# A change to a kernel

A Trainium2 kernel in Tile for eight cores. Each change is traced through the code before it is run; then its result is given, and at the end why.

## The inputs

From the reference program:

~~~python
D_MODEL = 2048
BATCH = 1
SEQ = 256
DEPTH = 1
SWA_Q_HEADS = 16
SWA_KV_HEADS = 2
SWA_HEAD_DIM = 64
SWA_WINDOW = 128
GDN_HEADS = 4
GDN_HEAD_DIM = 128
GDN_CONV = 4
GDN_CHUNK = 64
N_MEM = 256
XA_HEADS = 4
XA_HEAD_DIM = 128
D_FF = 4 * D_MODEL
N_BRANCH = 3
RMS_EPS = 1e-6
L2_EPS = 1e-6
SWA_Q_W = SWA_Q_HEADS * SWA_HEAD_DIM
SWA_KV_W = SWA_KV_HEADS * SWA_HEAD_DIM
GDN_W = GDN_HEADS * GDN_HEAD_DIM
XA_W = XA_HEADS * XA_HEAD_DIM
IN_SPLITS = (SWA_Q_W, SWA_KV_W, SWA_KV_W, 3 * GDN_W, GDN_HEADS, GDN_HEADS, GDN_W, XA_W, N_BRANCH * D_MODEL)
IN_WIDTH = sum(IN_SPLITS)
kernel_name = 'hybrid_swa_sink_gdn_memxattn_relu2_block'
_drawn_inputs = setup_float32
def setup_float32(seed: int = 0) -> dict:
    key = jax.random.key(0)
    ks = jax.random.split(key, 20)
    f32 = jnp.float32
    L, D = DEPTH, D_MODEL
    def nrm(k, shape, scale):
        return jax.random.normal(k, shape, f32) * scale
    x = nrm(ks[0], (BATCH, SEQ, D), 1.0)
    mem = nrm(ks[1], (BATCH, N_MEM, D), 1.0)
    g_mix = 1.0 + nrm(ks[2], (L, D), 0.02)
    w_in = nrm(ks[3], (L, D, IN_WIDTH), D ** -0.5)
    sinks = nrm(ks[4], (L, SWA_Q_HEADS), 0.5)
    conv_w = nrm(ks[5], (L, GDN_CONV, 3 * GDN_W), GDN_CONV ** -0.5)
    a_log = jnp.log(jax.random.uniform(ks[6], (L, GDN_HEADS), f32, 1.0, 16.0))
    dt = jnp.exp(jax.random.uniform(ks[7], (L, GDN_HEADS), f32, math.log(1e-3), math.log(1e-1)))
    dt_bias = dt + jnp.log(-jnp.expm1(-dt))
    gdn_norm_w = 1.0 + nrm(ks[8], (L, GDN_HEAD_DIM), 0.02)
    g_mem = 1.0 + nrm(ks[9], (L, D), 0.02)
    w_mem_kv = nrm(ks[10], (L, D, 2 * XA_W), D ** -0.5)
    w_swa_up = nrm(ks[11], (L, SWA_Q_W, D), SWA_Q_W ** -0.5)
    w_gdn_up = nrm(ks[12], (L, GDN_W, D), GDN_W ** -0.5)
    w_xa_up = nrm(ks[13], (L, XA_W, D), XA_W ** -0.5)
    w_out = nrm(ks[14], (L, D, D), D ** -0.5)
    g_mlp = 1.0 + nrm(ks[15], (L, D), 0.02)
    w_mlp_in = nrm(ks[16], (L, D, D_FF), D ** -0.5)
    w_mlp_out = nrm(ks[17], (L, D_FF, D), D_FF ** -0.5)
    g_final = 1.0 + nrm(ks[18], (D,), 0.02)
    return {'x': x, 'mem': mem, 'g_mix': g_mix, 'w_in': w_in, 'sinks': sinks, 'conv_w': conv_w,
            'a_log': a_log, 'dt_bias': dt_bias, 'gdn_norm_w': gdn_norm_w, 'g_mem': g_mem,
            'w_mem_kv': w_mem_kv, 'w_swa_up': w_swa_up, 'w_gdn_up': w_gdn_up, 'w_xa_up': w_xa_up,
            'w_out': w_out, 'g_mlp': g_mlp, 'w_mlp_in': w_mlp_in, 'w_mlp_out': w_mlp_out,
            'g_final': g_final}
def setup_float32(seed=0):
    import zlib
    import numpy as np
    out = dict(_drawn_inputs(seed))
    spreads = {}
    factors = {'g_mix': 4.746,
     'sinks': 200.0,
     'gdn_norm_w': 23.003,
     'g_mem': 36.314,
     'g_mlp': 13.191,
     'g_final': 22.861}
    for name, (base, spread) in spreads.items():
        noise = np.random.default_rng([zlib.crc32(name.encode()), seed]).standard_normal(out[name].shape)
        drawn = base * np.exp(spread * noise) if base else spread * noise
        out[name] = __import__('jax').numpy.asarray(drawn.astype(out[name].dtype))
    for name, factor in factors.items():
        out[name] = (out[name] * factor).astype(out[name].dtype)
    return out
def setup_inputs():
    return {k: jnp.asarray(v).astype(jnp.bfloat16) for k, v in setup_float32(0).items()}
~~~

## The kernel

This version passes the check below. Parts that the changes do not touch are left out, as marked.

~~~python
import numpy as np
import ml_dtypes
import concourse.bass as bass
from concourse import mybir
from concourse.kernels.custom_comms.mesh import tile_mesh_einops_device
BF = mybir.dt.bfloat16
F32 = mybir.dt.float32
F32R = mybir.dt.float32r
OP = mybir.AluOpType
AF = mybir.ActivationFunctionType
GROUPS = [list(range(8))]
EPS = 1e-6
NW = 15
DEPTH = 3
def input_shard_spec():
    return {"w_mem_kv": (None, None, ("core_a", "core_b", "hbm"))}
def _consts():
    i = np.arange(128)
    part, free = i[:, None], i[None, :]
    ident = (part == free)
    kj = np.arange(256)[None, :]
    band = (kj > part) & (kj <= part + 128)
# ... lines 23 to 30 left out
def kernel(tc, ins, outs):
    nc = tc.nc
    V, S, T, G, Y = nc.vector, nc.scalar, nc.tensor, nc.gpsimd, nc.sync
    pid = nc.partition_id()
# ... lines 35 to 42 left out
    DEP = mybir.DependencyInfo(mybir.DependencyClass.Sync, mybir.DependencyReason.DATA)
    es = ExitStack()
    with es:
        P0 = es.enter_context(tc.sbuf_pool(name="persist", bufs=1))
        PW = es.enter_context(tc.sbuf_pool(name="wide", bufs=NW))
        pt_cm = tc.sbuf_pool(name="temps", bufs=1)
        PT = pt_cm.__enter__()
        PS = es.enter_context(tc.psum_pool(name="psum", bufs=1))
        def ps_mm(shape, name, dt=F32):
            return PS.tile(shape, dt, name=name, tag="mm", bufs=3)
        def ps_w(shape, name, dt=F32):
            return PS.tile(shape, dt, name=name, tag="w", bufs=1)
        def ps_g(shape, name, dt=F32):
            return PS.tile(shape, dt, name=name, tag="g", bufs=2)
        def ps_t(shape, name, dt=BF):
            return PS.tile(shape, dt, name=name, tag="t", bufs=2)
        def wide(name, dt=BF):
            n = 4096 if dt == BF else 2048
            return PW.tile([128, n], dt, name=name, tag="w8")
        def act(o, i, f, **kw):
            return S.activation(o, i, f, **kw)
        def stt(o, a, s, b, op0, op1, **kw):
            return V.scalar_tensor_tensor(o, a, s, b, op0, op1, **kw)
        def exchange(o, i, name, **kw):
            tile_mesh_einops_device(tc, o, i, replica_groups=GROUPS, stream=name, **kw)
        bulk_q = []
        def bulk(o, i, bounded=True):
            d = Y.dma_start(out=o, in_=i)
            if bounded and len(bulk_q) >= DEPTH:
                tc.add_manual_dep(d.ins, bulk_q[-DEPTH].ins.name, DEP, reason="bounded loads in flight")
            bulk_q.append(d)
            return d
        def pk(n, w=128):
            return pack[:, 128 * n:128 * n + w]
        ident = P0.tile([128, 128], BF, name="ident")
        xt_w = wide("xt")
        xt = [xt_w[:, 2048 * h:2048 * h + 2048] for h in range(2)]
        vrow = P0.tile([16, 128], BF, name="vrow")
        vrow2 = P0.tile([16, 128], BF, name="vrow2")
# ... lines 82 to 92 left out
        G.dma_start(out=vrow2[12:13], in_=ins["gdn_norm_w"][0:1])
        G.dma_start(out=vrow2[13:15], in_=ins["g_mlp"][0, bass.ds(pid * 256, 256)].rearrange("(k p) -> k p", p=128))
        adt = P0.tile([128, 2], BF, name="adt")
        G.dma_start(out=adt[:, 0:1], in_=ins["a_log"][0:1, bass.ds(j2, 1)].broadcast_to([128, 1]))
        G.dma_start(out=adt[:, 1:2], in_=ins["dt_bias"][0:1, bass.ds(j2, 1)].broadcast_to([128, 1]))
        sinkb = P0.tile([128, 2], BF, name="sinkb")
        G.dma_start(out=sinkb[:], in_=ins["sinks"][0:1, bass.ds(pid * 2, 2)].broadcast_to([128, 2]))
        gmem = P0.tile([128, 16], BF, name="gmem")
        G.dma_start(out=gmem[:], in_=ins["g_mem"][0].rearrange("(p k) -> p k", k=16))
        wab = P0.tile([128, 16, 8], BF, name="wab")
        Y.dma_start(out=wab[:], in_=w_in[:, :, 2816:2824])
        pack = P0.tile([128, 7 * 128 + 384], BF, name="pack")
# ... lines 105 to 110 left out
        wkv8, wqc = wx[:, 0], wx[:, 1]
        wgate0 = wide("wgate0")[:].rearrange("p (k n) -> p k n", k=16)
        def load_gate(b, t):
            return [bulk(t[:, 8 * c:8 * c + 8], w_in[:, 8 * c:8 * c + 8, bass.ds(3848 + 2048 * b + pid * 256, 256)])
                    for c in range(2)]
# ... lines 116 to 118 left out
        gs = PT.tile([128, 8, 132], BF, name="gs")
        G.memset(gs[:], 0.0)
        onesf = P0.tile([128, 128], F32, name="onesf")
        G.memset(onesf[:], 1.0)
        onesr = P0.tile([128, 128], F32R, name="onesr")
        G.tensor_copy(onesr[:], onesf[:])
        identf = P0.tile([128, 128], F32, name="identf")
        G.tensor_copy(identf[:], ident[:])
        upf = P0.tile([128, 128], F32, name="upf")
        G.tensor_copy(upf[:], pk(0))
        upr = P0.tile([128, 128], F32R, name="upr")
        G.tensor_copy(upr[:], pk(0))
        identr = P0.tile([128, 128], F32R, name="identr")
        G.tensor_copy(identr[:], ident[:])
        epsc = P0.tile([128, 2], F32, name="epsc")
        V.memset(epsc[:, 0:1], EPS)
        V.memset(epsc[:, 1:2], 4 * EPS)
        hmask = P0.tile([128, 2], F32, name="hmask")
        V.memset(hmask[:], 0.0)
        V.memset(hmask[:, bass.ds(hh, 1)], 1.0)
        ss = P0.tile([128, 4], F32, name="ss")
        rs = P0.tile([128, 4], F32, name="rs")
        kvr = wide("kvr", F32)[:].rearrange("p (r f) -> p r f", r=8)
        junk, junk2 = [kvr.rearrange("p r f -> p (r f)")[:, 1024 * i:1024 * i + 1024].bitcast(BF) for i in range(2)]
        def rstd(o, i, n):
            act(o, i, AF.Ln, scale=1.0 / n, bias=epsc[:, 0:1])
            act(o, o, AF.Exp, scale=-0.5)
        rbc = P0.tile([128, 2, 256], F32, name="rbc")
        vec = P0.tile([128, 48], F32, name="vec")
        xg = wide("xg")[:].rearrange("p (k n) -> p k n", k=16)
        xr = [wide(f"xr{q}", F32R)[:].rearrange("p (k n) -> p k n", k=8) for q in range(2)]
        def rowbcast(which, scale):
            p = ps_t([128, 2, 128], f"prb{which}", F32)
            d = P0.tile([128, 2, 128], F32R, name=f"diag{which}")
            for h in range(2):
                V.tensor_scalar(d[:, h], identf[:], scale[:, h:h + 1], None, OP.mult)
                T.matmul(p[:, h], onesr[:], d[:, h], start=True, stop=True)
            V.tensor_copy(rbc[:, which], p[:].rearrange("p h f -> p (h f)"))
        mt_t = {}
        wkvf = wide("wkvf", F32R)[:].rearrange("p (k n) -> p k n", k=16)
        wqcf = wide("wqcf", F32R)[:].rearrange("p (k n) -> p k n", k=16)
        mr = [wide(f"mr{q}", F32R)[:].rearrange("p (k n) -> p k n", k=8) for q in range(2)]
        ET = mybir.EngineType
        with tc.manual_schedule(engines={ET.PE, ET.DVE, ET.Activation}):
            dg = PT.tile([128, 12, 128], BF, name="dg")
            warm = P0.tile([128, 512], BF, name="warm")
# ... lines 165 to 169 left out
            T.transpose(vps[:, 0:16], vrow[:], ident[0:16, 0:16])
            V.tensor_copy(vec[:, 0:16], vps[:, 0:16])
            act(junk, xt[0], AF.Square, accum_out=ss[:, 0:1])
            act(junk, xt[1], AF.Square, accum_out=ss[:, 1:2])
            rstd(rs[:, 0:2], ss[:, 0:2], 2048)
            xtp = {}
            for q, h in ((0, 0), (1, 0), (0, 1), (1, 1)):
                p = xtp[q, h] = (ps_w if (q, h) == (1, 1) else ps_mm)([128, 8, 128], f"xtp{h}{q}", BF)
                for k in range(8):
                    T.transpose(p[:, k], xt[h][:, 128 * (8 * q + k):128 * (8 * q + k) + 128], ident[:])
            for q in range(2):
                for h in range(2):
                    V.tensor_tensor(xg[:, 8 * q:8 * q + 8, 128 * h:128 * h + 128], xtp[q, h][:],
                                    vec[:, 8 * q:8 * q + 8].unsqueeze(2).broadcast_to([128, 8, 128]), OP.mult)
                    last_act = S.copy(xr[q][:, :, 128 * h:128 * h + 128], xtp[q, h][:])
            diag0 = P0.tile([128, 2, 128], F32R, name="diag0")
# ... lines 186 to 188 left out
            for q in range(2):
                for hl in range(2):
                    for k in range(8 * q, 8 * q + 8):
                        T.matmul(pg[hl][:], wg[:, k, 128 * hl:128 * hl + 128], xg[:, k], start=k == 0, stop=k == 15)
                    if (q, hl) == (1, 0):
                        prb0 = ps_t([128, 2, 128], "prb0", F32)
                        for h in range(2):
                            T.matmul(prb0[:, h], onesr[:], diag0[:, h], start=True, stop=True)
                        vps2 = ps_t([128, 48], "vps2", BF)
                        T.transpose(vps2[:, 0:15], vrow2[0:15], ident[0:15, 0:15])
            V.tensor_copy(rbc[:, 0], prb0[:].rearrange("p h f -> p (h f)"))
# ... lines 200 to 202 left out
            last_dve = V.tensor_copy(gs[:, 4:8], gs[:, 0:4])
            S.copy(vec[:, 32:47], vps2[:, 0:15])
            for c in range(4):
                act(dg[:, c], ident[:], AF.Copy, scale=vec[:, 32 + c:33 + c])
            for c in range(10, 12):
                G.tensor_scalar(dg[:, c], ident[:], vec[:, 32 + c:33 + c], None, OP.mult)
            pab = ps_t([128, 2, 8], "pab", F32)
            for h in range(2):
                for k in range(16):
                    last_pe = T.matmul(pab[:, h], xg[:, k, 128 * h:128 * h + 128], wab[:, k], start=k == 0, stop=k == 15)
        gr = PT.tile([128, 8, 132], BF, name="gr")
        exchange(gr[:], gs[:], "a2a", rearrange="R p S f -> S p R f")
        wgate = [wgate0] + [wide(f"wgate{b}")[:].rearrange("p (k n) -> p k n", k=16) for b in range(1, 3)]
        d = bulk(wsq[:, 8:16], w_in[:, 8:16, bass.ds(pid * 128, 128)])
        tc.add_manual_dep(d.ins, last_dve.ins.name, DEP, reason="behind the exchange")
        bulk(wskv[:, :, 0:64], w_in[:, :, bass.ds(1024 + g4 * 64, 64)])
        bulk(wskv[:, :, 64:128], w_in[:, :, bass.ds(1152 + g4 * 64, 64)])
        bulk(wkv8, ins["w_mem_kv"][0].rearrange("(p k) n -> p k n", k=16))
        load_gate(0, wgate0)
        bulk(wqc, w_in[:, :, bass.ds(3336 + j2 * 128, 128)])
        load_gate(1, wgate[1])
        load_gate(2, wgate[2])
        xo = P0.tile([128, 2, 256], BF, name="xo")
        for h in range(2):
            G.dma_start(out=xo[:, h], in_=ins["x"][0, 128 * h:128 * h + 128, bass.ds(pid * 256, 256)])
        wup = wide("wup")[:].rearrange("p (k n) -> p k n", k=16)
        kv = lambda n: ins[n][0].rearrange("(k p) n -> p k n", p=128)
        bulk(wup[:, 0:8], kv("w_swa_up")[:, :, bass.ds(pid * 256, 256)])
        bulk(wup[:, 12:16], kv("w_xa_up")[:, :, bass.ds(pid * 256, 256)])
        bulk(wup[:, 8:12], kv("w_gdn_up")[:, :, bass.ds(pid * 256, 256)])
        wout = wide("wout")[:].rearrange("p (k n) -> p k n", k=16)
        def fold(wd, wsrc, gv):
            for c in range(4):
                G.tensor_tensor(wd[:, 4 * c:4 * c + 4], wsrc[:, 4 * c:4 * c + 4],
                                gv[:, 4 * c:4 * c + 4].unsqueeze(2).broadcast_to([128, 4, 128]), OP.mult)
        queue, pend, bg = deque(), deque(), deque()
        held = [0]
        ready = set()
        def run(d, most):
            e = 0
            while d and not (d[0][0] == "p" and e) and not (d[0][0] == "e" and e >= most):
                kind, go = d.popleft()
                e += kind == "e"
                go()
        def drain(n=1000, m=None):
            m = n if m is None else m
            if m:
                run(bg, m)
            if n:
                run(pend, n)
            while n >= 1000 and (pend or bg):
                run(bg, n)
                run(pend, n)
        def fill(t, n=0, m=None):
            drain(n, m)
            while t > 0 and queue:
                cost, go = queue.popleft()
                go()
                t -= cost
        def fill_all():
            fill(1e9)
            drain()
        def need(*names):
            while not all(x in ready for x in names):
                if pend or bg:
                    drain(1)
                else:
                    queue.popleft()[1]()
        def later(n, cost, alloc, mm, stages, name=None, dest=None):
            box = []
            def free():
                held[0] -= 1
            def step(k):
                if k == 0:
                    while held[0] >= 2:
                        drain(1)
                    held[0] += 1
                    box.append(alloc())
                mm(box[0], k)
                if k == n - 1:
                    st = stages(box[0])
                    dq = pend if dest is None else dest
                    def first():
                        st[0]()
                        free()
                        if len(st) == 1:
                            ready.add(name)
                    def last():
                        st[-1]()
                        ready.add(name)
                    dq.append(("e", first))
                    dq.extend(("e", f) for f in st[1:-1])
                    if len(st) > 1:
                        dq.append(("e", last))
            for k in range(n):
                queue.append((cost, lambda k=k: step(k)))
        tg = P0.tile([128, 2, 3, 2, 128], BF, name="tg")
        def gate(h, b):
            tk = slice(128 * h, 128 * h + 128)
            def stages(p):
                gt = P0.tile([128, 2, 128], F32, name=f"gt{h}{b}", tag="gt", bufs=3)
                return [lambda: V.tensor_tensor(gt[:], p[:], rbc[:, 0, tk].unsqueeze(1).broadcast_to([128, 2, 128]), OP.mult),
                        lambda: V.tensor_scalar(gt[:], gt[:], -80.0, None, OP.max),
                        lambda: act(gt[:], gt[:], AF.Exp, scale=-1.0),
                        lambda: act(gt[:], gt[:], AF.Ln, bias=1.0),
                        lambda: act(tg[:, h, b], gt[:], AF.Exp, scale=-1.0)]
            later(32, 0.066, lambda: ps_mm([128, 2, 128], f"pgt{h}{b}"),
                  lambda p, n: T.matmul(p[:, n // 16], wgate[b][:, n % 16, 128 * (n // 16):128 * (n // 16) + 128], xg[:, n % 16, tk],
                                        start=n % 16 == 0, stop=n % 16 == 15), stages, f"g{h}{b}")
        order = tc.manual_schedule(engines={ET.PE, ET.DVE, ET.Activation})
        order.__enter__()
        mtp = []
        for q in range(2):
# ... lines 316 to 324 left out
        def mem_copy(q, h, e, eng):
            eng(mr[q][:, 4 * e:4 * e + 4, 128 * h:128 * h + 128], mtp[2 * q + h][:, 4 * e:4 * e + 4])
        abs_ = PT.tile([128, 2, 8], F32, name="abs_")
        for h in range(2):
            V.tensor_scalar(abs_[:, h], pab[:, h], rs[:, h:h + 1], None, OP.mult)
        ab = PT.tile([128, 2], F32, name="ab")
# ... lines 331 to 333 left out
        adf = PT.tile([128, 2], F32, name="adf")
        V.tensor_copy(adf[:], adt[:])
        sc = PT.tile([128, 16], F32, name="sc")
# ... lines 337 to 349 left out
        gB = PT.tile([128, 2, 128], F32R, name="gB")
# ... lines 351 to 359 left out
        kvs = PT.tile([128, 256], F32, name="kvs")
        qc = PT.tile([128, 128], F32, name="qc")
        qT = PT.tile([128, 256], BF, name="qT")
        kvT = PT.tile([128, 256], BF, name="kvT")
# ... lines 364 to 366 left out
        qk4 = PT.tile([128, 4, 132], BF, name="qk4")
# ... lines 368 to 373 left out
        row = PT.tile([128, 257], F32, name="row")
        V.tensor_copy(row[:], pgc[:])
        gc = row[:, 256:257]
        d1 = PT.tile([128, 128], F32, name="d1")
        dT = PT.tile([128, 128], F32, name="dT")
# ... lines 379 to 382 left out
        dTm = PT.tile([128, 128], F32, name="dTm")
        V.tensor_tensor(dTm[:], dT[:], upf[:], OP.mult)
        D4 = PT.tile([128, 4, 128], F32, name="D4")
# ... lines 386 to 391 left out
        th = PT.tile([128, 3, 128], F32, name="th")
# ... lines 393 to 395 left out
        s2 = PT.tile([128, 3, 128], F32, name="s2")
        V.tensor_tensor(s2[:], th[:], cv[:], OP.mult)
        sq = PT.tile([128, 2, 128], F32R, name="sq")
        act(sq[:], s2[:, 0:2], AF.Square)
        e1r = PT.tile([128, 128], F32, name="e1r")
# ... lines 401 to 405 left out
        diag1 = P0.tile([128, 2, 128], F32R, name="diag1")
        box1 = []
        def rstd_mem():
            rstd(rs[:, 2:4], ss[:, 2:4], 2048)
        def diag_mem():
            for h in range(2):
                V.tensor_scalar(diag1[:, h], identf[:], rs[:, 2 + h:3 + h], None, OP.mult)
        def bcast_mem():
            box1.append(ps_t([128, 2, 128], "prb1", F32))
            for h in range(2):
                T.matmul(box1[0][:, h], onesr[:], diag1[:, h], start=True, stop=True)
        for e in range(2):
            mem_copy(1, 0, e, V.tensor_copy)
        kd = PT.tile([128, 256], BF, name="kd")
        vt = PT.tile([128, 2, 64], BF, name="vt")
        wst = PT.tile([128, 6, 4], F32, name="wst")
        sk4 = PT.tile([128, 2, 2], F32, name="sk4")
        skf = sk4[:].rearrange("p a b -> p (a b)")
        sp = PT.tile([128, 2, 384], F32, name="sp")
        spn = PT.tile([128, 2, 384], BF, name="spn")
        spt = PT.tile([128, 6, 128], BF, name="spt")
        sa = PT.tile([128, 384], BF, name="sa")
# ... lines 428 to 430 left out
        def w_kv():
            pkd = tl["kd"] = ps_t([128, 256], "pkd", F32)
            T.matmul(pkd[:], pack[0:64, 6 * 128:7 * 128], kvT[0:64], start=True, stop=True)
            pvt = tl["vt"] = ps_t([128, 2, 128], "pvt")
            for t in range(2):
                T.transpose(pvt[:, t], kvT[:, 128 * t:128 * t + 128], ident[:])
        def w_kvc():
            S.copy(kd[:], tl["kd"][:])
            V.tensor_copy(vt[:], tl["vt"][:, :, 64:128])
            V.tensor_copy(sk4[:], sinkb[:].unsqueeze(1).broadcast_to([128, 2, 2]))
        def w_score(a):
            r = slice(64 * a, 64 * a + 64)
            p = tl["pw", a] = ps_w([128, 384], f"pw{a}")
            T.matmul(p[:], ident[:], mask, start=True, stop=False)
            T.matmul(p[:, 128:384], qT[r, 128:256], kd[r, :], start=False, stop=False)
            T.matmul(p[:, 0:128], qT[r, 0:128], kd[r, 0:128], start=False, stop=True)
        def w_max(a):
            V.tensor_reduce(wst[:, 0, a:a + 1], tl["pw", a][:, 0:128], mybir.AxisListType.X, OP.max)
            V.tensor_reduce(wst[:, 0, 2 + a:3 + a], tl["pw", a][:, 128:384], mybir.AxisListType.X, OP.max)
        def w_stat(a):
            c = slice(a, 4, 2)
            stt(wst[:, 1, c], wst[:, 0, c], 0.125, skf[:, c], OP.mult, OP.max)
            V.tensor_scalar(wst[:, 2, c], wst[:, 1, c], -1.0, None, OP.mult)
            V.tensor_tensor(wst[:, 3, c], skf[:, c], wst[:, 1, c], OP.subtract)
        def w_exp(a):
            for n in range(2):
                i = 2 * n + a
                act(sp[:, a, cs[n]], tl["pw", a][:, cs[n]], AF.Exp, scale=0.125, bias=wst[:, 2, i:i + 1], accum_out=wst[:, 4, i:i + 1])
        def w_den():
            act(wst[:, 3], wst[:, 3], AF.Exp)
            V.tensor_tensor(wst[:, 5], wst[:, 3], wst[:, 4], OP.add)
            V.reciprocal(wst[:, 5], wst[:, 5])
        def w_norm(a, eng):
            for n in range(2):
                i = 2 * n + a
                if eng is S:
                    act(spn[:, a, cs[n]], sp[:, a, cs[n]], AF.Copy, scale=wst[:, 5, i:i + 1])
                else:
                    V.tensor_scalar(spn[:, a, cs[n]], sp[:, a, cs[n]], wst[:, 5, i:i + 1], None, OP.mult)
        def w_tr(a):
            p = tl["pst", a] = ps_t([128, 3, 128], f"pst{a}")
            for t in range(3):
                T.transpose(p[:, t], spn[:, a, 128 * t:128 * t + 128], ident[:])
        def w_trc(a):
            (S.copy if a else V.tensor_copy)(spt[:, 3 * a:3 * a + 3], tl["pst", a][:])
        def w_out():
            pso = tl["pso"] = ps_t([128, 256], "pso", F32)
            for a in range(2):
                r = slice(64 * a, 64 * a + 64)
                T.matmul(pso[r, 0:128], vt[:, 0], spt[:, 3 * a], start=True, stop=True)
                T.matmul(pso[r, 128:256], vt[:, 0], spt[:, 3 * a + 1], start=True, stop=False)
                T.matmul(pso[r, 128:256], vt[:, 1], spt[:, 3 * a + 2], start=False, stop=True)
        def w_send():
            V.tensor_copy(sa[:, 0:256], tl["pso"][:])
        def kvt_done(p):
            V.tensor_tensor(kvT[:], p[:], rbc[:, 0], OP.mult)
            bg.extend([("p", w_kv), ("e", w_kvc), ("p", lambda: w_score(0)), ("e", lambda: w_max(0)), ("e", lambda: w_stat(0)),
                       ("e", lambda: w_exp(0)), ("p", lambda: w_score(1)), ("e", lambda: w_max(1)), ("e", lambda: w_stat(1)),
                       ("e", lambda: w_exp(1)), ("e", w_den), ("e", lambda: w_norm(0, V)), ("e", lambda: w_norm(1, S)),
                       ("p", lambda: w_tr(0)), ("p", lambda: w_tr(1)), ("e", lambda: w_trc(0)), ("e", lambda: w_trc(1)),
                       ("p", w_out), ("e", w_send)])
        gjunk = PT.tile([128, 2, 128], F32, name="gjunk")
        def gram(p, n):
            q, h, k = n // 16, n // 8 % 2, n % 8
            a = mr[q][:, k, 128 * h:128 * h + 128]
            T.matmul(p[:, h, q], a, a, start=k == 0, stop=k == 7)
        def gram_sum(p, h):
            stt(gjunk[:], p[:, h], 1.0, identf[:].unsqueeze(1).broadcast_to([128, 2, 128]), OP.mult, OP.mult,
                accum_out=ss[:, 2 + h:3 + h])
        def gram_done(p):
            gram_sum(p, 0)
            gram_sum(p, 1)
            pend.extendleft(reversed([("e", rstd_mem), ("e", diag_mem), ("p", bcast_mem),
                                      ("e", lambda: V.tensor_copy(rbc[:, 1], box1[0][:].rearrange("p h f -> p (h f)")))]))
        def kv_done(p):
            V.tensor_tensor(kvs[:], p[:], rbc[:, 1], OP.mult)
            exchange(kvr, kvs[:], "kv", repeat="R p f -> S p R f")
            fold(wqcf, wqc, vec)
        fill(0.131 * 8)
        later(32, 0.066, lambda: ps_t([128, 2, 2, 128], "gram", F32), gram, lambda p: [lambda: gram_done(p)], "gram")
        fill(0.066 * 16)
        rest = list(queue)
        queue.clear()
        later(16, 0.131, lambda: ps_mm([128, 256], "pkvs"),
              lambda p, k: T.matmul(p[:], wskv[:, k], xg[:, k], start=k == 0, stop=k == 15),
              lambda p: [lambda: kvt_done(p)], "kvT", bg)
        queue.extend(rest)
        later(16, 0.131, lambda: ps_mm([128, 256], "pmk"),
              lambda p, k: T.matmul(p[:], wkvf[:, k], mr[k // 8][:, k % 8], start=k == 0, stop=k == 15),
              lambda p: [lambda: kv_done(p)], "kv")
        later(16, 0.066, lambda: ps_mm([128, 128], "pqc"),
              lambda p, k: T.matmul(p[:], wqcf[:, k], xr[k // 8][:, k % 8, bass.ds(hh * 128, 128)], start=k == 0, stop=k == 15),
              lambda p: [lambda: V.tensor_tensor(qc[:], p[:], rbc[:, 0, bass.ds(hh * 128, 128)], OP.mult)], "qc")
        gate(0, 0)
        gate(0, 1)
        gate(0, 2)
        gate(1, 0)
# ... lines 528 to 531 left out
        rn = PT.tile([128, 2, 128], F32, name="rn")
        act(rn[:], pss[:], AF.Ln, bias=epsc[:, 0:1])
        act(rn[:], rn[:], AF.Exp, scale=-0.5)
        for e in range(2):
            mem_copy(1, 1, e, S.copy)
        fold(wkvf, wkv8, gmem)
        qkh = PT.tile([128, 2, 128], F32R, name="qkh")
        V.tensor_tensor(qkh[:], s2[:, 0:2], rn[:], OP.mult)
        fill(0.6, 1)
        qh, kh = qkh[:, 0], qkh[:, 1]
        DSC = 128.0 ** -0.5
        pkk = ps_g([128, 2, 128], "pkk")
        T.matmul(pkk[:], kh, qkh[:], start=True, stop=True)
        L4 = PT.tile([128, 4, 128], F32R, name="L4")
        kk = pkk[:, 1].unsqueeze(1).broadcast_to([128, 2, 128])
        V.tensor_tensor(L4[:, 0:2], kk, D4[:, 0:2], OP.mult)
        Q0 = PT.tile([128, 2, 128], F32R, name="Q0")
        V.tensor_tensor(Q0[:], identf[:].unsqueeze(1).broadcast_to([128, 2, 128]), L4[:, 0:2].bitcast(F32), OP.subtract)
        fill(0.6, 2)
        def f32(t):
            return t.bitcast(F32)
        def double(n, A, Q, nf, extra=None):
            pq2 = ps_g([128, 3, 128], f"dq{n}")
            T.matmul(pq2[:, 2], A[:, 0], A[:, 1], start=True, stop=True)
            T.matmul(pq2[:, 0], A[:, 1], Q[:, 0], start=True, stop=True)
            T.matmul(pq2[:, 1], Q[:, 0], A[:, 1], start=True, stop=True)
            b4 = PT.tile([128, 128], F32R, name=f"b4{n}")
            S.copy(b4[:], pq2[:, 2])
            Q1 = PT.tile([128, 2, 128], F32R, name=f"q1{n}")
            V.tensor_tensor(Q1[:], f32(Q[:]), pq2[:, 0:2], OP.add)
            if extra:
                extra()
            fill(nf, 2)
            pq4 = ps_g([128, 2, 128], f"dr{n}")
            T.matmul(pq4[:, 0], b4[:], Q1[:, 0], start=True, stop=True)
            T.matmul(pq4[:, 1], Q1[:, 0], b4[:], start=True, stop=True)
            Q2 = PT.tile([128, 2, 128], F32R, name=f"q2{n}")
            V.tensor_tensor(Q2[:], f32(Q1[:]), pq4[:], OP.add)
            fill(nf, 2)
            return Q2
        ps1 = ps_g([128, 2, 128], "ps1")
        T.matmul(ps1[:, 0], L4[:, 1], L4[:, 0], start=True, stop=True)
        T.matmul(ps1[:, 1], L4[:, 0], L4[:, 1], start=True, stop=True)
        A2 = PT.tile([128, 2, 128], F32R, name="A2")
        S.copy(A2[:], ps1[:])
        V.tensor_tensor(L4[:, 2:4], kk, D4[:, 2:4], OP.mult)
        qkt = PT.tile([128, 128], F32R, name="qkt")
        stt(qkt[:], pkk[:, 0], DSC, dTm[:], OP.mult, OP.mult)
        fill(0.6, 2)
        X8 = double(0, A2, Q0, 0.6)
        ps4 = ps_g([128, 2, 128], "ps4")
        T.matmul(ps4[:, 0], X8[:, 1], L4[:, 2], start=True, stop=True)
        ps4_mm = T.matmul(ps4[:, 1], L4[:, 2], X8[:, 1], start=True, stop=True)
        AB = PT.tile([128, 2, 128], F32R, name="AB")
        S.copy(AB[:], ps4[:])
        fill(0.6, 2)
        pkv = ps_t([128, 2, 128], "pkv", F32)
        T.transpose(pkv[:, 0], s2[:, 2], identf[:])
        T.transpose(pkv[:, 1], f32(kh), identf[:])
        ps5 = ps_g([128, 4, 128], "ps5")
        T.matmul(ps5[:, 2], AB[:, 1], AB[:, 0], start=True, stop=True)
        T.matmul(ps5[:, 3], AB[:, 0], AB[:, 1], start=True, stop=True)
        T.matmul(ps5[:, 0], AB[:, 1], X8[:, 0], start=True, stop=True)
        T.matmul(ps5[:, 1], X8[:, 0], AB[:, 1], start=True, stop=True)
        A2b = PT.tile([128, 2, 128], F32R, name="A2b")
        S.copy(A2b[:], ps5[:, 2:4])
        Q0b = PT.tile([128, 2, 128], F32R, name="Q0b")
        V.tensor_tensor(Q0b[:], f32(X8[:]), ps5[:, 0:2], OP.subtract)
        fill(0.6, 2)
        uwr = PT.tile([128, 2, 128], F32R, name="uwr")
        kdec = PT.tile([128, 128], F32R, name="kdec")
        qd = PT.tile([128, 128], F32, name="qd")
        def kv_scale():
            V.tensor_scalar(uwr[:, 0], pkv[:, 0], beta, None, OP.mult)
            V.tensor_scalar(uwr[:, 1], pkv[:, 1], sc[:, 10:11], None, OP.mult)
            V.tensor_scalar(kdec[:], pkv[:, 1], sc[:, 13:14], None, OP.mult)
            stt(qd[:], f32(qh), DSC, e1r[:], OP.mult, OP.mult)
        zt = PT.tile([128, 128], F32, name="zt")
        act(zt[:], qk4[:, 3, 3:131], AF.Exp, scale=-1.0)
        act(zt[:], zt[:], AF.Ln, bias=1.0)
        act(zt[:], zt[:], AF.Exp, scale=-1.0)
        zs = PT.tile([128, 128], F32, name="zs")
        stt(zs[:], qk4[:, 3, 3:131], vec[:, 44:45], zt[:], OP.mult, OP.mult)
        X = double(1, A2b, Q0b, 0.6, kv_scale)
        ps8 = ps_g([128, 3, 128], "ps8")
        T.matmul(ps8[:, 0], L4[:, 3], X[:, 1], start=True, stop=True)
        T.matmul(ps8[:, 1:3], X[:, 1], uwr[:], start=True, stop=True)
        PTt = PT.tile([128, 128], F32R, name="PTt")
        S.copy(PTt[:], ps8[:, 0])
        w0 = PT.tile([128, 2, 128], F32R, name="w0")
        V.tensor_copy(w0[:], ps8[:, 1:3])
        fill(0.6, 2)
        ps9 = ps_g([128, 2, 128], "ps9")
        T.matmul(ps9[:], PTt[:], w0[:], start=True, stop=True)
        uw = PT.tile([128, 2, 128], F32R, name="uw")
        V.tensor_tensor(uw[:], f32(w0[:]), ps9[:], OP.subtract)
        fill(0.6)
        psl = ps_g([128, 128], "psl")
        T.matmul(psl[:], kdec[:], uw[:, 0], start=True, stop=True)
        ssend = PT.tile([128, 128], BF, name="ssend")
        V.tensor_copy(ssend[:], psl[:])
        srecv = PT.tile([128, 8, 128], BF, name="srecv")
        exchange(srecv[:], ssend[:], "state", repeat="R p f -> S p R f")
        def out_start(po, n):
            osq = PT.tile([128, 128], F32R, name=f"osq{n}")
            act(osq[:], po[:], AF.Square)
            oz = PT.tile([128, 128], F32, name=f"oz{n}")
            V.tensor_tensor(oz[:], po[:], zs[:], OP.mult)
            return osq, oz
        def out_end(osq, oz, n):
            pos = ps_g([128, 128], f"pos{n}")
            pm = T.matmul(pos[:], onesr[:], osq[:], start=True, stop=True)
            orr = PT.tile([128, 128], F32, name=f"orr{n}")
            rstd(orr[:], pos[:], 128)
            V.tensor_tensor(sb[n][:], oz[:], orr[:], OP.mult)
            exchange(gb[n][:], sb[n][:], f"gdn{n}", repeat="R p f -> S p R f")
            return pm
        gb = [P0.tile([128, 8, 128], BF, name=f"gb{h}") for h in range(2)]
        sb = [PT.tile([128, 128], BF, name=f"sb{h}") for h in range(2)]
        po0 = ps_g([128, 128], "po0")
        po0_mm = T.matmul(po0[:], uw[:, 0], qkt[:], start=True, stop=True)
        o0 = out_start(po0, 0)
        pqw = ps_g([128, 128], "pqw")
        T.matmul(pqw[:], uw[:, 1], qkt[:], start=True, stop=True)
        zz = PT.tile([128, 128], F32R, name="zz")
        zz_op = V.tensor_tensor(zz[:], qd[:], pqw[:], OP.subtract)
        kvrf = kvr.rearrange("p r f -> p (r f)")
        mk = PT.tile([128, 256], F32, name="mk")
        mvT = PT.tile([128, 256], F32, name="mvT")
        mv = PT.tile([128, 2, 128], BF, name="mv")
        need("kvT", "qT", "qc", "kv")
        V.tensor_copy(mk[:], kvrf[:, bass.ds(j2 * 256, 256)])
        V.tensor_copy(mvT[:], kvrf[:, bass.ds(j2 * 256 + 1024, 256)])
        fill(0.4, 0, 2)
        psx = ps_g([128, 256], "psx")
        T.matmul(psx[:], qc[:], mk[:], start=True, stop=True)
        pmv = ps_t([128, 2, 128], "pmv", F32)
        for t in range(2):
            T.transpose(pmv[:, t], mvT[:, 128 * t:128 * t + 128], identf[:])
        XS = 128.0 ** -0.5
        xst = PT.tile([128, 4], F32, name="xst")
        V.tensor_reduce(xst[:, 0:1], psx[:], mybir.AxisListType.X, OP.max)
        V.tensor_scalar(xst[:, 1:2], xst[:, 0:1], -XS, None, OP.mult)
        xp = PT.tile([128, 256], F32, name="xp")
        act(xp[:], psx[:], AF.Exp, scale=XS, bias=xst[:, 1:2], accum_out=xst[:, 2:3])
        fill(0.4, 0, 2)
        out_end(*o0, 0)
        V.tensor_copy(mv[:], pmv[:])
        V.reciprocal(xst[:, 3:4], xst[:, 2:3])
        xpn = PT.tile([128, 256], BF, name="xpn")
        V.tensor_scalar(xpn[:], xp[:], xst[:, 3:4], None, OP.mult)
        fill(0.6, 0, 2)
        pxt = ps_g([128, 2, 128], "pxt", BF)
        for t in range(2):
            T.transpose(pxt[:, t], xpn[:, 128 * t:128 * t + 128], ident[:])
        xpt = PT.tile([128, 2, 128], BF, name="xpt")
        V.tensor_copy(xpt[:], pxt[:])
        while bg:
            fill(0.5, 0, 2)
        fill(0.4)
        pxo = ps_g([128, 128], "pxo")
        for t in range(2):
            pxo_mm = T.matmul(pxo[:], mv[:, t], xpt[:, t], start=t == 0, stop=t == 1)
        S.copy(sa[:, 256:384], pxo[:])
        ga = wide("ga")[:, 0:3072].rearrange("p (r f) -> p r f", r=8)
        exchange(ga, sa[:], "attn", repeat="R p f -> S p R f")
        sin = PT.tile([128, 128], F32R, name="sin")
        V.tensor_scalar(sin[:], srecv[:].rearrange("p r f -> p (r f)")[:, bass.ds(j2 * 256, 128)], hmask[:, 1:2], None, OP.mult)
        fill(0.4)
        po = ps_g([128, 128], "po")
        T.matmul(po[:], uw[:, 0], qkt[:], start=True, stop=False)
        T.matmul(po[:], sin[:], zz[:], start=False, stop=True)
        o1 = out_start(po, 1)
        fill(0.5, 2)
        out_end(*o1, 1)
        xres = P0.tile([128, 2, 2, 128], F32, name="xres")
        for h in range(2):
            p = ps_t([128, 2, 128], f"pxr{h}")
            for m in range(2):
                T.transpose(p[:, m], xo[:, h, 128 * m:128 * m + 128], ident[:])
            V.tensor_copy(xres[:, h], p[:])
        drain()
        need("g01", "g02")
        wmi, wmo, rg = [None] * 4, [None] * 4, [None] * 4
        def load(t, c, e, after):
            if t is wout:
                d = bulk(wout[:, 8 * e:8 * e + 8], kv("w_out")[:, 8 * e:8 * e + 8, bass.ds(pid * 256, 256)])
                tc.add_manual_dep(d.ins, after.ins.name, DEP, reason="between exchanges")
                return
            src = kv("w_mlp_in")[:, 8 * e:8 * e + 8, bass.ds(pid * 1024 + 256 * c, 256)] if t is wmi else \
                kv("w_mlp_out")[:, 16 * c + 8 * e:16 * c + 8 * e + 8, bass.ds(pid * 256, 256)]
            d = bulk(t[c][:, 8 * e:8 * e + 8], src, t is wmi)
            tc.add_manual_dep(d.ins, after.ins.name, DEP, reason="between exchanges")
        for t, c in ((wmi, 0), (wmi, 1), (wmi, 2), (rg, 0), (wmi, 3), (wmo, 0), (wmo, 1), (wmo, 2), (wmo, 3), (rg, 1), (rg, 2), (rg, 3)):
            n = "wmi" if t is wmi else "wmo" if t is wmo else "rg"
            t[c] = wide(f"{n}{c}")[:].rearrange("p (k n) -> p k n", k=16)
        pieces = deque([(wout, 0, 0), (wout, 0, 1)])
        pieces.extend((t, c, e) for t in (wmi, wmo) for c in range(4) for e in range(2))
        def load_next(n, after):
            for _ in range(n):
                if pieces:
                    load(*pieces.popleft(), after)
        load_next(4, zz_op)
        gf = P0.tile([128, 256], BF, name="gf")
        bulk(gf[:], ins["g_final"][bass.ds(pid * 256, 256)].unsqueeze(0).broadcast_to([128, 256]))
        load_next(3, pxo_mm)
        gm, hT, g3, hqs = [], [], [], []
        pt_cm.__exit__(None, None, None)
        PL = es.enter_context(tc.sbuf_pool(name="late", bufs=1, reuse_waits="tile"))
        def up(h):
            tk = slice(128 * h, 128 * h + 128)
            ms = PL.tile([128, 2, 128], BF, name=f"ms{h}")
            pa = ps_mm([128, 2, 128], f"pua{h}")
            pc = ps_t([128, 2, 128], f"puc{h}", F32)
            pb = ps_g([128, 2, 128], f"pub{h}")
            for m in range(2):
                c = slice(128 * m, 128 * m + 128)
                for k in range(4):
                    T.matmul(pb[:, m], wup[:, 8 + k, c], gb[h][:, 2 * k + h], start=k == 0, stop=k == 3)
            tb = PL.tile([128, 2, 128], F32, name=f"tb{h}")
            V.tensor_tensor(tb[:], tg[:, h, 1], pb[:], OP.mult)
            for m in range(2):
                c = slice(128 * m, 128 * m + 128)
                for k in range(4):
                    T.matmul(pc[:, m], wup[:, 12 + k, c], ga[:, 2 * k + h, 256:384], start=k == 0, stop=k == 3)
            tcx = PL.tile([128, 2, 128], F32, name=f"tcx{h}")
            V.tensor_tensor(tcx[:], tg[:, h, 2], pc[:], OP.mult)
            V.tensor_tensor(tb[:], tb[:], tcx[:], OP.add)
            for m in range(2):
                c = slice(128 * m, 128 * m + 128)
                for k in range(8):
                    pa_mm = T.matmul(pa[:, m], wup[:, k, c], ga[:, k, tk], start=k == 0, stop=k == 7)
            ta = PL.tile([128, 2, 128], F32, name=f"ta{h}")
            V.tensor_tensor(ta[:], tg[:, h, 0], pa[:], OP.mult)
            ms_op = V.tensor_tensor(ms[:], tb[:], ta[:], OP.add)
            if h == 0:
                load_next(1, ms_op)
            t = PL.tile([128, 8, 2, 128], BF, name=f"gm{h}")
            exchange(t[:].rearrange("p r m f -> p r (m f)"), ms[:].rearrange("p m f -> p (m f)"), f"mrg{h}",
                     repeat="R p f -> S p R f")
            gm.append(t)
        def proj(h):
            ht = PL.tile([128, 2, 128], F32, name=f"hT{h}")
            hs = PL.tile([128, 2, 128], BF, name=f"hs{h}")
            p = ps_mm([128, 2, 128], f"pwo{h}")
            for m in range(2):
                for r in range(16):
                    mo = T.matmul(p[:, m], wout[:, r, 128 * m:128 * m + 128], gm[h][:, r // 2, r % 2], start=r == 0, stop=r == 15)
            V.tensor_tensor(ht[:], p[:], xres[:, h], OP.add)
            hs_op = V.tensor_tensor(hs[:, 0:2], ht[:], vec[:, 45:47].unsqueeze(2).broadcast_to([128, 2, 128]), OP.mult)
            hq = PL.tile([128, 2, 128], F32R, name=f"hq{h}")
            act(hq[:], ht[:], AF.Square)
            t = PL.tile([128, 8, 2, 128], BF, name=f"g3{h}")
            exchange(t[:].rearrange("p r m f -> p r (m f)"), hs[:].rearrange("p m f -> p (m f)"), f"h{h}",
                     repeat="R p f -> S p R f")
            load_next(6 * h + 2, hs_op)
            hqs.append(hq)
            g3.append(t)
            hT.append(ht)
        up(0)
        fill_all()
        up(1)
        proj(0)
        proj(1)
        order.__exit__(None, None, None)
        rg = [t.rearrange("p k n -> p (k n)").rearrange("p (r m t) -> p r m t", r=8, m=4) for t in rg]
        for h in range(2):
            for c in range(4):
                p = ps_mm([128, 2, 128], f"pmi{h}{c}")
                for e in range(2):
                    for k in range(16):
                        mi = T.matmul(p[:, e], wmi[c][:, k, 128 * e:128 * e + 128], g3[h][:, k // 2, k % 2],
                                      start=k == 0, stop=k == 15)
                rl = PL.tile([128, 2, 128], F32, name=f"rl{h}{c}", tag="rl", bufs=2)
                act(rl[:], p[:], AF.Relu)
                if c % 2 == 0:
                    rt = PL.tile([128, 4, 128], BF, name=f"rt{h}{c}")
                V.tensor_tensor(rt[:, 2 * (c % 2):2 * (c % 2) + 2], rl[:], p[:], OP.mult)
                if c % 2:
                    q = 2 * h + c // 2
                    exchange(rg[q].rearrange("p r m t -> p r (m t)"), rt[:].rearrange("p m t -> p (m t)"), f"act{q}",
                             repeat="R p f -> S p R f")
        hrow, hsum = [], []
        hst = PL.tile([128, 2, 2], F32, name="hst")
        for h in range(2):
            p = ps_t([128, 260], f"pht{h}", F32)
            for m in range(2):
                T.transpose(p[:, 128 * m:128 * m + 128], hT[h][:, m], identf[:])
            for m in range(2):
                T.matmul(p[:, 256:258], hqs[h][:, m], onesr[:, 0:2], start=m == 0, stop=m == 1)
            t = PL.tile([128, 256], F32, name=f"hrow{h}")
            S.copy(t[:], p[:, 0:256])
            V.tensor_copy(hst[:, h], p[:, 256:258])
            hrow.append(t)
        hsg = PL.tile([128, 8, 4], F32, name="hsg")
        exchange(hsg[:], hst[:].rearrange("p h c -> p (h c)"), "hsum", repeat="R p f -> S p R f")
        hss = PL.tile([128, 4], F32, name="hss")
# ... lines 829 to 831 left out
        for h in range(2):
            po_ = ps_mm([128, 256], f"pmo{h}")
            n = 0
            for q in range(2):
# ... lines 836 to 840 left out
            x2 = PL.tile([128, 256], F32, name=f"x2{h}")
            stt(x2[:], po_[:], hss[:, 2 * h:2 * h + 1], hrow[h][:], OP.mult, OP.add)
            fo = PL.tile([128, 258], BF, name=f"fo{h}")
            fj = PL.tile([128, 256], F32, name=f"fj{h}")
            fs = PL.tile([128, 3], F32, name=f"fs{h}")
# ... lines 846 to 849 left out
            frb = PL.tile([128, 8, 258], BF, name=f"fr{h}")
# ... lines 851 to 853 left out
            ot = PL.tile([128, 8, 256], BF, name=f"ot{h}")
# ... lines 855 to 858 left out
~~~

## The check

Each version is built for the chip and then run in the instruction-level simulator with its race detector on. The run must end, and the outputs must be finite and agree with the reference within bounds. A version can fail by a data race, a semaphore race, a deadlock, NaN or inf, wrong values, a read of memory that it has not written, or a refusal by the build. The simulator fills memory that was never written with NaN and refuses most reads of bytes that still belong to an earlier tile. Tile gives a tile its slot at its first write; tiles of one tag take their slots in the order in which the code first writes them, while other ready work may be reordered; a deadlock over slots is found when the kernel is built. The race detector takes semaphore waits and drains, with what follows from them, as order. Queue order serves between TensorE's matmuls and transposes, except in the row-tile case below; on another engine it does not order a compute instruction's write after an earlier compute instruction's read, whatever the distance. It also counts as data races, when nothing orders them, two engines on one PSUM bank and 32-partition quadrant, reads included; two matmuls from different row tiles of one tiling mode into one bank and quadrant; and two Pool instructions in which different Q7 cores both read or both write the same 16 partitions, the cores being counted from each operand's start partition. A wait on an engine's compute instruction covers its earlier compute instructions. Most reads of SBUF or PSUM bytes last written under another tensor's name are refused, padding included.

## Change 1, to the kernel above

~~~diff
--- before.py
+++ after.py
@@ -231,6 +231,7 @@
         bulk(wup[:, 12:16], kv("w_xa_up")[:, :, bass.ds(pid * 256, 256)])
         bulk(wup[:, 8:12], kv("w_gdn_up")[:, :, bass.ds(pid * 256, 256)])
         wout = wide("wout")[:].rearrange("p (k n) -> p k n", k=16)
+        bulk(wout[:, 0:8], kv("w_out")[:, 0:8, bass.ds(pid * 256, 256)])
         def fold(wd, wsrc, gv):
             for c in range(4):
                 G.tensor_tensor(wd[:, 4 * c:4 * c + 4], wsrc[:, 4 * c:4 * c + 4],
@@ -246,10 +247,10 @@
                 go()
         def drain(n=1000, m=None):
             m = n if m is None else m
+            if n:
+                run(pend, n)
             if m:
                 run(bg, m)
-            if n:
-                run(pend, n)
             while n >= 1000 and (pend or bg):
                 run(bg, n)
                 run(pend, n)
@@ -578,14 +579,17 @@
         qkt = PT.tile([128, 128], F32R, name="qkt")
         stt(qkt[:], pkk[:, 0], DSC, dTm[:], OP.mult, OP.mult)
         fill(0.6, 2)
-        X8 = double(0, A2, Q0, 0.6)
+        X8 = double(0, A2, Q0, 0.5)
         ps4 = ps_g([128, 2, 128], "ps4")
         T.matmul(ps4[:, 0], X8[:, 1], L4[:, 2], start=True, stop=True)
         ps4_mm = T.matmul(ps4[:, 1], L4[:, 2], X8[:, 1], start=True, stop=True)
         AB = PT.tile([128, 2, 128], F32R, name="AB")
         S.copy(AB[:], ps4[:])
         fill(0.6, 2)
-        pkv = ps_t([128, 2, 128], "pkv", F32)
+        while held[0] >= 2:
+            drain(1)
+        held[0] += 1
+        pkv = ps_mm([128, 2, 128], "pkv")
         T.transpose(pkv[:, 0], s2[:, 2], identf[:])
         T.transpose(pkv[:, 1], f32(kh), identf[:])
         ps5 = ps_g([128, 4, 128], "ps5")
@@ -605,14 +609,17 @@
             V.tensor_scalar(uwr[:, 0], pkv[:, 0], beta, None, OP.mult)
             V.tensor_scalar(uwr[:, 1], pkv[:, 1], sc[:, 10:11], None, OP.mult)
             V.tensor_scalar(kdec[:], pkv[:, 1], sc[:, 13:14], None, OP.mult)
-            stt(qd[:], f32(qh), DSC, e1r[:], OP.mult, OP.mult)
+            G.tensor_scalar(e1r[:], e1r[:], DSC, None, OP.mult)
+            G.tensor_tensor(qd[:], f32(qh), e1r[:], OP.mult)
+            held[0] -= 1
         zt = PT.tile([128, 128], F32, name="zt")
         act(zt[:], qk4[:, 3, 3:131], AF.Exp, scale=-1.0)
         act(zt[:], zt[:], AF.Ln, bias=1.0)
         act(zt[:], zt[:], AF.Exp, scale=-1.0)
         zs = PT.tile([128, 128], F32, name="zs")
-        stt(zs[:], qk4[:, 3, 3:131], vec[:, 44:45], zt[:], OP.mult, OP.mult)
-        X = double(1, A2b, Q0b, 0.6, kv_scale)
+        G.tensor_scalar(zt[:], zt[:], vec[:, 44:45], None, OP.mult)
+        G.tensor_tensor(zs[:], qk4[:, 3, 3:131], zt[:], OP.mult)
+        X = double(1, A2b, Q0b, 0.5, kv_scale)
         ps8 = ps_g([128, 3, 128], "ps8")
         T.matmul(ps8[:, 0], L4[:, 3], X[:, 1], start=True, stop=True)
         T.matmul(ps8[:, 1:3], X[:, 1], uwr[:], start=True, stop=True)
@@ -662,7 +669,7 @@
         need("kvT", "qT", "qc", "kv")
         V.tensor_copy(mk[:], kvrf[:, bass.ds(j2 * 256, 256)])
         V.tensor_copy(mvT[:], kvrf[:, bass.ds(j2 * 256 + 1024, 256)])
-        fill(0.4, 0, 2)
+        fill(0.8, 0, 2)
         psx = ps_g([128, 256], "psx")
         T.matmul(psx[:], qc[:], mk[:], start=True, stop=True)
         pmv = ps_t([128, 2, 128], "pmv", F32)
@@ -674,13 +681,11 @@
         V.tensor_scalar(xst[:, 1:2], xst[:, 0:1], -XS, None, OP.mult)
         xp = PT.tile([128, 256], F32, name="xp")
         act(xp[:], psx[:], AF.Exp, scale=XS, bias=xst[:, 1:2], accum_out=xst[:, 2:3])
-        fill(0.4, 0, 2)
-        out_end(*o0, 0)
-        V.tensor_copy(mv[:], pmv[:])
         V.reciprocal(xst[:, 3:4], xst[:, 2:3])
         xpn = PT.tile([128, 256], BF, name="xpn")
         V.tensor_scalar(xpn[:], xp[:], xst[:, 3:4], None, OP.mult)
-        fill(0.6, 0, 2)
+        V.tensor_copy(mv[:], pmv[:])
+        fill(1.0, 0, 2)
         pxt = ps_g([128, 2, 128], "pxt", BF)
         for t in range(2):
             T.transpose(pxt[:, t], xpn[:, 128 * t:128 * t + 128], ident[:])
@@ -695,6 +700,7 @@
         S.copy(sa[:, 256:384], pxo[:])
         ga = wide("ga")[:, 0:3072].rearrange("p (r f) -> p r f", r=8)
         exchange(ga, sa[:], "attn", repeat="R p f -> S p R f")
+        out_end(*o0, 0)
         sin = PT.tile([128, 128], F32R, name="sin")
         V.tensor_scalar(sin[:], srecv[:].rearrange("p r f -> p (r f)")[:, bass.ds(j2 * 256, 128)], hmask[:, 1:2], None, OP.mult)
         fill(0.4)
@@ -711,7 +717,7 @@
                 T.transpose(p[:, m], xo[:, h, 128 * m:128 * m + 128], ident[:])
             V.tensor_copy(xres[:, h], p[:])
         drain()
-        need("g01", "g02")
+        need("g00", "g01", "g02")
         wmi, wmo, rg = [None] * 4, [None] * 4, [None] * 4
         def load(t, c, e, after):
             if t is wout:
@@ -725,7 +731,7 @@
         for t, c in ((wmi, 0), (wmi, 1), (wmi, 2), (rg, 0), (wmi, 3), (wmo, 0), (wmo, 1), (wmo, 2), (wmo, 3), (rg, 1), (rg, 2), (rg, 3)):
             n = "wmi" if t is wmi else "wmo" if t is wmo else "rg"
             t[c] = wide(f"{n}{c}")[:].rearrange("p (k n) -> p k n", k=16)
-        pieces = deque([(wout, 0, 0), (wout, 0, 1)])
+        pieces = deque([(wout, 0, 1)])
         pieces.extend((t, c, e) for t in (wmi, wmo) for c in range(4) for e in range(2))
         def load_next(n, after):
             for _ in range(n):
@@ -734,7 +740,7 @@
         load_next(4, zz_op)
         gf = P0.tile([128, 256], BF, name="gf")
         bulk(gf[:], ins["g_final"][bass.ds(pid * 256, 256)].unsqueeze(0).broadcast_to([128, 256]))
-        load_next(3, pxo_mm)
+        load_next(2, pxo_mm)
         gm, hT, g3, hqs = [], [], [], []
         pt_cm.__exit__(None, None, None)
         PL = es.enter_context(tc.sbuf_pool(name="late", bufs=1, reuse_waits="tile"))
@@ -764,8 +770,7 @@
             ta = PL.tile([128, 2, 128], F32, name=f"ta{h}")
             V.tensor_tensor(ta[:], tg[:, h, 0], pa[:], OP.mult)
             ms_op = V.tensor_tensor(ms[:], tb[:], ta[:], OP.add)
-            if h == 0:
-                load_next(1, ms_op)
+            load_next(2 + h, ms_op)
             t = PL.tile([128, 8, 2, 128], BF, name=f"gm{h}")
             exchange(t[:].rearrange("p r m f -> p r (m f)"), ms[:].rearrange("p m f -> p (m f)"), f"mrg{h}",
                      repeat="R p f -> S p R f")
@@ -789,11 +794,10 @@
             g3.append(t)
             hT.append(ht)
         up(0)
+        need("g10", "g11")
+        proj(0)
         fill_all()
         up(1)
-        proj(0)
-        proj(1)
-        order.__exit__(None, None, None)
         rg = [t.rearrange("p k n -> p (k n)").rearrange("p (r m t) -> p r m t", r=8, m=4) for t in rg]
         for h in range(2):
             for c in range(4):
@@ -807,10 +811,13 @@
                 if c % 2 == 0:
                     rt = PL.tile([128, 4, 128], BF, name=f"rt{h}{c}")
                 V.tensor_tensor(rt[:, 2 * (c % 2):2 * (c % 2) + 2], rl[:], p[:], OP.mult)
+                if h == 0 and c == 1:
+                    proj(1)
                 if c % 2:
                     q = 2 * h + c // 2
                     exchange(rg[q].rearrange("p r m t -> p r (m t)"), rt[:].rearrange("p m t -> p (m t)"), f"act{q}",
                              repeat="R p f -> S p R f")
+        order.__exit__(None, None, None)
         hrow, hsum = [], []
         hst = PL.tile([128, 2, 2], F32, name="hst")
         for h in range(2):
~~~

### Trace

1. The diff, hunk by hunk.
 - wout: the first half is loaded early by `bulk`, so its tag "w8" slot is claimed earlier.
 - drain: `pend` now runs before `bg`.
 - double 0 and 1: the fills go from 0.6 to 0.5.
 - pkv: moved from PSUM tag "t" to "mm", under `held`.
 - kv_scale and zs: two `stt` become four Pool instructions on e1r, qd, zt, zs.
 - Cross attention: fills are merged, the `mv` copy comes earlier, and `out_end(*o0, 0)` moves behind the attn exchange.
 - `need` gains "g00".
 - Loads: `pieces` loses one entry and the `load_next` counts change.
 - Tail: proj(0) before up(1), proj(1) inside the MLP loop, and `order.__exit__` after that loop.

2. wout bytes. The new load fills `wout[:, 0:8]` from `kv("w_out")[:, 0:8, ...pid * 256...]`, which is what `load(wout, 0, 0)` loaded. `pieces` starts with (wout,0,1), which writes 8:16. `kv` is defined three lines above. All 16 k-blocks are written once under this name.

3. Does the early claim exhaust the 15 "w8" slots? Some wide tiles are made in lines left out (105 to 110, 116 to 118), so the total is approximate. First writes up to here: xt, the mem tile, wg, the wsq/wskv pair, wx, wgate0, kvr, xg, xr0, xr1, wgate1, wgate2, wup, then wout, about 14. mr0 is 15, and mr1, wkvf and wqcf follow. They need three freed slots: xt (last read by the transposes and Squares), wg (last read by the pg matmuls) and the mem tile (last read by the mtp transposes). None of those reads depends on mr1, wkvf or wqcf. ga then finds wx, mr or wkvf free after the kv stage. One more tile on the left-out side only uses up a further freed slot. No cycle is visible.

4. Load counts. There are 17 pieces: one wout, eight wmi, eight wmo. `load_next(4, zz_op)`: wout second half, wmi0 both halves, wmi1 first half. `load_next(2, pxo_mm)`: wmi1 second, wmi2 first. up(0) takes 2: wmi2 second, wmi3 first. proj(0) takes 2: wmi3 second, wmo0 first. up(1) takes 3: wmo0 second, wmo1 both. proj(1) asks for 8 and finds the last 4. So wmi is fully issued before the MLP loop reads it, and wmo before the last loop.
 Live slots at proj(0): xg, wgate2, wup, wout, ga, wmi0 to 3, wmo0, which is 10. In the MLP, after wup, ga and wout: 8 weights plus 4 rg, which is 12. Both fit in 15.

5. drain. Can swapping the deques split a PSUM producer from its reader? `run` executes a "p" only while e == 0, and the following "e" goes in the same call because e < most. So w_kv with w_kvc, bcast_mem with its copy, and w_out with w_send stay together. gram_done pushes rstd_mem, diag_mem, bcast_mem and the copy to the front of `pend`, ahead of kv_done, which reads rbc[:, 1]. The swap keeps each deque's internal order.
 Tag "t" has two buffers. While gram holds one, pkd takes the other and pvt can follow when `S.copy(kd[:], ...)` frees it. That copy needs no later PE work.

6. The new loop `while held[0] >= 2: drain(1)` spins for ever in Python if two held tiles are both unfinished in `queue`. Only gram and kvT can be interleaved like that. Let the left-out lines 528 to 531 fill nothing. kvT has 16 steps of 0.131: fill(0.6, 1) runs 5, the next 0.6 reaches 10, the next 15, and the first 0.5 in double(0) runs the 16th and goes on with gram (0.369 left, 6 steps). The second 0.5 first drains `bg`, which runs kvt_done and its `free`. Any left-out fill only moves this earlier. At the loop at most one held tile is unfinished; the others sit in pend or bg, where drain(1) lowers the count. The loop ends.

7. pkv in "mm". With pkv counted, the later() tiles and pkv total at most 2, against 3 buffers. A following `step(0)` meeting held 2 has pkv plus a tile already finished, since the queue is first-in first-out and gram precedes pmk, so drain frees one. `held[0] -= 1` comes after the three reads of pkv in kv_scale. The shape [128,2,128] F32 is 1 KiB, inside one bank, and both transposes keep F32 in and out. The move also takes pressure off "t".

8. Pool operands. The Trainium skill's PSUM page says GpSimd cannot touch PSUM. e1r, qkh, qd, zt, vec, qk4 and zs are all P0 or PT tiles in SBUF, so this is legal. `G.tensor_scalar(e1r[:], e1r[:], DSC...)` scales before the product: qh·(DSC·e1r) equals the old value up to rounding. No printed later line reads e1r except qd; its definition lies in lines 401 to 405, before this. zt is read only by zs, and vec[:, 44] is still the factor.

9. Is the Pool pair a race? The scaled e1r is written, then read by the next Pool instruction. The skill's GPSIMD page warns that consecutive Pool instructions are no barrier between cores. Both operands start at partition 0 and span 128, so each core reads what it wrote itself; moreover Tile tracks the read-after-write on e1r and zt. The in-place write of zt follows the ACT Exp through a tracked dependency. zz on DVE reads qd, and out_start reads zs, also tracked. Closed.

10. Cross attention. pmv is now released sooner, before fill(1.0, 0, 2), so bg gets both "t" slots. mv is written before pxo. Tag "g" order: po0 and pqw, psx, pxt, pxo, pos0, po, pos1; each tile's reader is emitted before the second-next allocation. osq0 and oz0 are separately named PT tiles and survive the delay. gb[0] is still exchanged before up(0) reads it, and `pt_cm.__exit__` still comes after out_end(…, 1).

11. Tail. `need("g10", "g11")` runs the queue until those gates are ready; g12 is not begun, so pwo0 finds an "mm" slot. fill_all then finishes g12 before up(1) reads tg[:, 1, 2]. The gates use P0 and PW tiles, so the closed PT pool does not matter. proj(0) waits on mrg0, which every core sends in up(0), before waiting; h0 is sent in proj(0) and pmi00 waits on it; mrg1 goes out in up(1) before proj(1). Each wait has its send earlier in the common order.

12. proj(1) at h == 0, c == 1 comes after rl and rt are emitted, so pmi01 has its readers and "mm" has room. g3[1] is appended before h == 1 uses it, and hT and hqs keep order 0, 1. The `rg` rebinding does not affect `load`, which tests only wmi and wout. Extending the manual order over the MLP leaves each engine's readers after its writers: rl has 2 buffers and its product is emitted in the same trip.

13. Weighing. No certain fault appears. The riskiest new access is pkv in "mm" with its spin loop, closed by kvT finishing in the first fill of double(0) and by `free` in `first`. Next is the earlier wout slot, whose exact count partly rests on left-out lines. The forecast is that the version passes.

Verdict before the run: it passes the check (chance of passing: 83 in 100).

### Result

The version read memory that it had not written, or went out of bounds.

~~~text
concourse.bass_interp.WorkerFailure: Worker process crashed during simulation: 1 (exit code 1), 2 (exit code 1), 3 (exit code 1), 4 (exit code 1), 5 (exit code 1), 6 (exit code 1), 7 (exit code 1), 8 (exit code 1)
Worker 1 raised RuntimeError: Attempt to read data for sbuf tensor wqcf_177 (id: 38) accessed memory that's potentially conflicting with
- mt_141 (line 61, id: 16)
(The other workers' errors are in this exception's `raised`, and on stderr.)
~~~

## Trying a fix

The message: a read of wqcf_177 met bytes still belonging to mt_141, the slot's earlier tile, so wqcf was unwritten. Only pqc's matmuls read wqcf, and its fold is issued by kv_done, which waits in pend while fill pops further matmuls. If lines 528 to 531 fill nothing and 16 gram steps remain, the old fills probably end exactly on pmk's 16th step, in double(1)'s first fill; the next drain runs kv_done. With 0.5, pmk stands at 4, 9 and 13; double(1)'s second fill runs 3 (0.393) and, with 0.107 left, two pqc steps before kv_done. The likely trigger is the 0.6 to 0.5 change. Pqc must not start before "kv" is ready, whatever the fills. Waiting at its allocation keeps the fills and the exchange-then-fold order; likely the other queued stages have their need calls or deque order.

~~~diff
--- before.py
+++ after.py
@@ -520,5 +520,8 @@
               lambda p, k: T.matmul(p[:], wkvf[:, k], mr[k // 8][:, k % 8], start=k == 0, stop=k == 15),
               lambda p: [lambda: kv_done(p)], "kv")
-        later(16, 0.066, lambda: ps_mm([128, 128], "pqc"),
+        def qc_tile():
+            need("kv")
+            return ps_mm([128, 128], "pqc")
+        later(16, 0.066, qc_tile,
               lambda p, k: T.matmul(p[:], wqcf[:, k], xr[k // 8][:, k % 8, bass.ds(hh * 128, 128)], start=k == 0, stop=k == 15),
               lambda p: [lambda: V.tensor_tensor(qc[:], p[:], rbc[:, 0, bass.ds(hh * 128, 128)], OP.mult)], "qc")
~~~

At pqc's first step the queue has already issued all of pmk, so kv_done is in pend or done; need only drains, never pops another matmul, and ends once the fold is issued. No buffer or slot is added, and rbc[:, 1] is still copied before kv_done. The risk is a second fault the crash hid, in the reordered tail or the Pool scalings, or a changed interleaving of the "t" tiles. Chance of passing: 78 in 100.

The patched version passed the check.

The run confirms that a read of `wqcf` emitted ahead of its write was the fault; the patched version was not run on a chip. The patch is a cure. It gives up `pqc` steps ahead of `kv_done`'s multiply and exchange; no part of the change is lost. The fill counts guess at left-out lines, so that the 0.5 is what moved the boundary is inferred, not shown by the run. "the other queued stages have their need calls or deque order" is unproven for `w_score`: it reads `qT` from `bg` without a `need`, and `qT`'s writer is left out.

## Why change 1 failed

The rule: `later` only queues the work, `fill`, `drain` and `need` make the emission order, and Tile makes a read wait only for writes already emitted. `fill` drains only at its start, so a fill that finishes `pmk` with budget left goes straight on to `pqc`, unless `held[0]` is at 2 and `step(0)` drains. Here `kv_scale` had already lowered it to 1.

Before the change only the arithmetic of the budgets protected these lines. Without the cure a chip would multiply stale `mt` bytes: harm, by the code (not run).

The trace in hindsight. Step 6 ran the fill budgets with real numbers, "goes on with gram (0.369 left, 6 steps)", but only to prove that the spin loop ends; it stopped before `pmk` and `pqc`. Step 5 said "The swap keeps each deque's internal order" and never asked whether `queue` may overtake `pend`, where `kv_done` holds the fold. Step 3 counted `wqcf` as an ordinary first write without asking when that write is emitted relative to its reader.

Listing what each entry after `pmk` reads would have shown it: `T.matmul(p[:], wqcf[:, k], ...)` had no `need` and no fold ahead of it, only the fill boundary that the 0.5 moves. The patched version puts that `need` there. Step 7 noted the `held[0] -= 1` in `kv_scale`, but not that the lowered count lets `step(0)` through without a drain.

Step 13 weighed only the spin loop and the early `wout` slot, so its "No certain fault appears" left the fold out. Step 2 miscounts harmlessly: `kv` is defined five lines above the new load, not three.

To carry over. When a change alters fill budgets or held counts in a software work queue, list for each queued reader the entry that writes its operand. Check that the write is still emitted first under the new budgets and counts; where the writing entry is queued ahead and adds its name to `ready` after the write, a `need` for that name at the reader makes that hold for any budget.
